# A change to a kernel

A Trainium2 kernel in raw Bass. Each change is traced through the code before it is run; then its result is given, and at the end why.

## The inputs

From the reference program:

~~~python
D_MODEL = 2048
BATCH = 1
SEQ = 256
DEPTH = 1
CHUNK = 64
N_MIXERS = 4
CONV_KERNEL = 31
LN_EPS = 1e-5
RWKV_HEAD_DIM = 64
RWKV_HEADS = D_MODEL // RWKV_HEAD_DIM
DECAY_LORA = 96
AAA_LORA = 96
GATE_LORA = 256
GN_EPS = 64e-5
SHORT_KERNEL = 3
FOX_HEAD_DIM = 128
FOX_HEADS = D_MODEL // FOX_HEAD_DIM
Q_BLOCK = 128
D_FF = 4 * D_MODEL
RMS_EPS = 1e-6
D_MIX = D_MODEL
D_POOL = D_MIX // 2
POOL_WINDOWS = (2, 4, 8, 16)
N_POOL_GROUPS = len(POOL_WINDOWS)
POOL_GROUP = D_POOL // N_POOL_GROUPS
D_ATTN = D_MIX - D_POOL
N_HEADS = 8
HEAD_DIM = D_ATTN // N_HEADS
IDX_HEADS = 16
IDX_DIM = 64
INDEXER_SCALE = (IDX_HEADS * IDX_DIM) ** -0.5
MAX_TOPK = 256
N_BUCKETS = 32
MAX_DISTANCE = 128
PEER_HEADS = 8
PEER_KEYS = 128
N_EXPERTS = PEER_KEYS * PEER_KEYS
PEER_QDIM = 256
PEER_HALF = PEER_QDIM // 2
PEER_TOPK = 16
PEER_CHUNK = 128
ALPHA = (2 * DEPTH) ** 0.25
BETA = (8 * DEPTH) ** -0.25
NEG_INF = -1e30
D_IN = sum(SPLIT_SIZES)
_drawn_inputs = setup_inputs
def setup_inputs(seed=0):
    out = dict(first_inputs(seed))
    for name, value in second_inputs(seed + 1).items():
        if name != "x":
            out[name + "_2"] = value
    return out
def setup_inputs(seed=0):
    import zlib
    import numpy as np
    out = dict(_drawn_inputs(seed))
    spreads = {}
    factors = {'norm1_g': 3.041,
     'cc_b_in': 3.117,
     'cc_ln_g': 2.944,
     'cc_ln_b': 3.298,
     'ln2_b_2': 2.79,
     'norm2_g': 3.358,
     'cc_dw_b': 3.354,
     'cc_b_out': 3.996}
    for name, (base, spread) in spreads.items():
        noise = np.random.default_rng([zlib.crc32(name.encode()), seed]).standard_normal(out[name].shape)
        drawn = base * np.exp(spread * noise) if base else spread * noise
        out[name] = __import__('jax').numpy.asarray(drawn.astype(out[name].dtype))
    for name, factor in factors.items():
        out[name] = (out[name] * factor).astype(out[name].dtype)
    return out
~~~

## The kernel

This version passes the check below. Parts that the changes do not touch are left out, as marked.

~~~python
from contextlib import ExitStack
import concourse.bass as bass
from concourse import mybir
F32 = mybir.dt.float32
F32R = mybir.dt.float32r
U32 = mybir.dt.uint32
ACT = mybir.ActivationFunctionType
ALU = mybir.AluOpType
AX = mybir.AxisListType.X
P = 128
TOK = 256
NT = TOK // P
D = 2048
KT = D // P
D_FF = 4 * D
TAPS = 31
PAD = TAPS - 1
PE_TAPS, LAST_TAPS = 2, 11
CONV_STEPS = 2 * (TAPS - PE_TAPS + 1)
LAST_STEPS = 2 * (TAPS - LAST_TAPS + 1)
LN_EPS, RMS_EPS = 1e-5, 1e-6
# ... lines 22 to 34 left out
SLOTS = PEER_HEADS * PEER_TOPK
RING = 8
DENSE = 1472
CUTS = (0, 512, 1024, DENSE)
# ... lines 39 to 42 left out
G_IN, G_OUT, G_MLP, G_PROJ, G_MIX, G_QRY, G_END = 0, 8, 12, 44, 54, 58, 62
SUBS = 8
# ... lines 45 to 47 left out
PROJ_ORDER = (8, 9, 0, 1, 4, 5, 2, 3, 6, 7)
def build(nc, a, out):
    with ExitStack() as ctx:
        def sem(name):
            return ctx.enter_context(nc.semaphore(name))
        def at(name, offset, shape, dtype=F32):
            return nc.alloc_sbuf_tensor_at(name, [shape[0], *shape[1:]], dtype, offset=offset)
        KB = 1024
        base = (nc.sbuf_base + 63) // 64 * 64
        o_x, o_t, o_ah, o_al = base, base + 16 * KB, base + 32 * KB, base + 48 * KB
        o_raw, o_hi, o_lo = base + 64 * KB, base + 96 * KB, base + 112 * KB
        o_z = base + 128 * KB
        o_c = o_z + 64 * KB
        X = at("X", o_x, [P, KT, TOK])
        T = at("T", o_t, [P, KT, TOK])
        fold = T[:, KT - 4:KT]
        A = at("A", o_ah, [P, 2, KT, TOK], F32R)
        assert o_al == o_ah + KT * TOK * 4
# ... lines 66 to 70 left out
        o = o_c + C_END * 4
        VT = at("VT", o, [P, V_END]); o += V_END * 4
        dwT = at("dwT", o, [P, KT, 32]); o += KT * 32 * 4
        mean_sb = at("mean_sb", o, [P, TOK]); o += TOK * 4
# ... lines 75 to 90 stand in the diff
        B_hi, B_lo = B[:, 0], B[:, 1]
        upad = at("upad", o_z + 48 * KB, [P, 2, PAD + TOK])
        sig = at("sig", o_z + 51 * KB, [P, 2, TOK])
        diag = at("diag", o_z + 53 * KB, [P, 2, LAST_TAPS, P])
# ... lines 95 to 100 left out
        wt = at("wt", o_z + 48 * KB, [P, KT, 144])
# ... lines 102 to 152 left out
        rows = at("rows", o_raw, [P, RING, D])
# ... lines 154 to 167 left out
        gb = at("gb", base, [P, 2, D])
        y = at("y", base + 16 * KB, [P, NT, D])
        mixed = at("mixed", base + 32 * KB, [P, NT, D])
        def psum(name):
# ... lines 172 to 177 stand in the diff
        raw_in = sems(*[f"raw_in{c}" for c in range(4)])
        hi_done, lo_done = sems("hi_done", "lo_done")
        sub_used = sem("sub_used")
        bank_done = sems(*[f"bank_done{m}" for m in range(4)])
        bank_free = sems(*[f"bank_free{m}" for m in range(4)])
        passed = sem("passed")
        consts_in, cst2_in, rows_in = sems("consts_in", "cst2_in", "rows_in")
        part_in = sems(*[f"part_in{c}" for c in range(4)])
        xsq_ok, xsc_ok = sems("xsq_ok", "xsc_ok")
        xadd_ok, ssq_ok, sum_ok, proj_ok = sems("xadd_ok", "ssq_ok", "sum_ok", "proj_ok")
        vt_ps, vt_ok, x_ps, x_ok = sems("vt_ps", "vt_ok", "x_ps", "x_ok")
        rbB_ok, brow_ps, brow_ok, brow_out = sems("rbB_ok", "brow_ps", "brow_ok", "brow_out")
        conv_step, dve_step, diag_ok, taps_ps = sems("conv_step", "dve_step", "diag_ok", "taps_ps")
        rsq_ok, hidh_ok, hid_ok = sems("rsq_ok", "hidh_ok", "hid_ok")
        NORMS = ("rms1", "lnc", "rms2", "rms3", "ln1")
        n_mean, n_meansb, n_cent, n_sq, n_var, n_eps, n_root, n_out, n_hi, n_op = (
# ... lines 194 to 200 stand in the diff
        idx_ps, idx_rel, idx_acc = sems("idx_ps", "idx_rel", "idx_acc")
        v_ps, v_ok, lg_ps, lg_ok, cen_ok, exp_ok, prob_ok = sems(
            "v_ps", "v_ok", "lg_ps", "lg_ok", "cen_ok", "exp_ok", "prob_ok")
        pT_ps, pT_ok, att_ps, att_hi, att_lo = sems("pT_ps", "pT_ok", "att_ps", "att_hi", "att_lo")
        subk_in, subT_ps, subT_ok, hn_ps, hn_ok = sems("subk_in", "subT_ps", "subT_ok", "hn_ps", "hn_ok")
        key_ps, key_ok, gcen_ok, gexp_ok, eid_ok = sems(
            "key_ps", "key_ok", "gcen_ok", "gexp_ok", "eid_ok")
        row_in = sems(*[f"row_in{j}" for j in range(RING)])
        row_used, ering_ok, dots_ok, gelu_ok, coef_ok = sems("row_used", "ering_ok", "dots_ok", "gelu_ok", "coef_ok")
        keyT_ps, keyT_ok, coefT_ps, coefT_ok, oh_ok, quad_ps, mat_ok = sems(
            "keyT_ps", "keyT_ok", "coefT_ps", "coefT_ok", "oh_ok", "quad_ps", "mat_ok")
        key_neg_ok = sem("key_neg_ok")
        vhi_ok, vlo_ok, ghi_ok, glo_ok, piece_used, vring_ok = sems(
            "vhi_ok", "vlo_ok", "ghi_ok", "glo_ok", "piece_used", "vring_ok")
        alpha_ps, rest_ok, mixed_ok = sems("alpha_ps", "rest_ok", "mixed_ok")
        gb_in, var_ok, rt_ok, y_ok, y_out = sems("gb_in", "var_ok", "rt_ok", "y_ok", "y_out")
# ... lines 217 to 238 left out
        def _(sp):
# ... lines 240 to 244 left out
            def chunk(c, view, g, G):
                sp.wait_ge(lo_done, G * SUBS + (2 * c + 2 - SUBS))
# ... lines 247 to 249 left out
            for c in range(4):
                cols = slice(c * D // 4, (c + 1) * D // 4)
                sp.dma_start(xnat[:, :, cols], a["x"][0].rearrange("(t p) d -> p t d", p=P)[:, :, cols]
                             ).then_inc(part_in[c], 16)
# ... lines 254 to 256 left out
            with sp.Fori(1, G_OUT) as g:
                for c in range(4):
                    sp.wait_ge(lo_done, g * SUBS + (2 * c + 2 - SUBS))
# ... lines 260 to 276 left out
            def value_rows(i, slot):
                sp.dma_start(v_raw[:, slot], w_v[bass.ds(i, 1)].rearrange("o p n -> (o p) n")
                             ).then_inc(part_in[slot], 16)
# ... lines 280 to 287 left out
            for i, name in enumerate(("ln2_g", "ln2_b")):
                sp.dma_start(gb[:, i, :], a[name].broadcast_to([P, D])).then_inc(gb_in, 16)
            for t in range(NT):
                for half in range(2):
                    cols = slice(half * D // 2, (half + 1) * D // 2)
                    sp.wait_ge(y_ok, 2 * t + half + 1)
                    sp.dma_start(out[0, t * P:(t + 1) * P, cols], y[:, t, cols]).then_inc(y_out, 16)
            sp.wait_ge(y_out, 2 * 16 * NT)
        @block.gpsimd
        def _(pool):
            with pool.Fori(0, G_END) as G:
                for s in range(SUBS):
                    pool.wait_ge(hi_done, G * SUBS + (s + 1))
                    nc.gpsimd.tensor_tensor(w_lo[:, s % 4], raw[:, s // 2, 2 * (s % 2):2 * (s % 2) + 2, :],
                                            w_hi[:, s % 4].bitcast(F32), ALU.subtract).then_inc(lo_done, 1)
            def gather(table, t, first, n):
                with pool.Fori(0, n // (2 * RING)) as r:
                    for half in range(2):
# ... lines 306 to 308 left out
                        pool.wait_ge(ering_ok, 2 * r + (half + 1 + first // RING))
                        for j in range(RING):
                            pool.wait_ge(row_used, (2 * r + half) * RING + (first + j + 1))
# ... lines 312 to 339 left out
            half = SLOTS // RING
# ... lines 341 to 345 left out
        def _(pe):
            def group(hi, lo, G, ready, base, step, order, hooks, both=None):
                for s in range(SUBS):
# ... lines 349 to 351 left out
                    pe.wait_ge(lo_done, G * SUBS + (s + 1))
                    for m in range(4):
                        if s == 0:
                            pe.wait_ge(bank_free[m], G + 1)
                        for k in range(2):
                            wh = w_hi[:, s % 4, k, order[m] * P:(order[m] + 1) * P]
                            wl = w_lo[:, s % 4, k, order[m] * P:(order[m] + 1) * P]
                            dst, kt = bank[m][:, 0:TOK], 2 * s + k
# ... lines 360 to 368 left out
                        if s == SUBS - 1:
                            last.then_inc(bank_done[m], 1)
                    if s < SUBS - 1:
# ... lines 372 to 377 left out
            def column_means(dst, src, ready, done):
                for k in range(KT):
                    ready(k)
                    last = nc.tensor.matmul(dst[:, 0:TOK], ones, src[:, k, :], start=(k == 0), stop=(k == KT - 1))
                last.then_inc(done, 1)
            def mean_of_sum(ready, value, done):
                pe.wait_ge(ready, value)
                nc.tensor.matmul(misc[0][:, 0:TOK], ones, tile_sum[:], start=True, stop=True).then_inc(done, 1)
            for m in range(4):
                pe.sem_inc(bank_free[m], 1)
            pe.wait_ge(consts_in, 16 * 12)
            nc.tensor.transpose(bank[0][:, 0:P], vrow[:, 0, :], ident)
            nc.tensor.transpose(bank[0][:, P:V_END], vrow[0:V_END - P, 1, :], ident[0:V_END - P, 0:V_END - P]
# ... lines 391 to 417 stand in the diff
                if h >= 4:
                    pe.wait_ge(brow_ok, h - 3)
                nc.tensor.matmul(misc[h % 4][:, 0:384], rbB[:, h, :], cst[0:BUCKETS, C_HOT:C_HOT + 384],
                                 start=True, stop=True).then_inc(brow_ps, 1)
            def taps(g, n=PE_TAPS):
                pe.wait_ge(brow_ok, HEADS)
                pe.wait_ge(diag_ok, g * (2 * PE_TAPS) + 2 * n)
                for i in range(2):
# ... lines 426 to 430 left out
                    last.then_inc(taps_ps, 1)
            with pe.Fori(1, 8) as g:
                group(A_hi, A_lo, g, n_op["rms1"], 0, 1, swap, {1: lambda: taps(g - 1)})
            taps(7, LAST_TAPS)
            pe.wait_ge(bank_free[0], 9)
            column_means(bank[0], Z, lambda k: pe.wait_ge(conv_step, CONV_STEPS * (k // 2 + 1) if k < 14 else 7 * CONV_STEPS + LAST_STEPS),
                         n_mean["lnc"])
            column_means(misc[1], T, lambda k: pe.wait_ge(n_sq["lnc"], k // 4 + 1), n_var["lnc"])
            groups(B_hi, B_lo, G_OUT, 4, n_op["lnc"], both=B)
# ... lines 440 to 447 left out
            def index_scores(b, heads):
                nk = P * (b + 1)
                per = 512 // nk
# ... lines 451 to 461 left out
            pe.wait_ge(n_out["rms3"], 2 * KT)
# ... lines 463 to 492 left out
            def logits(b, at_bank):
                nk = P * (b + 1)
                per = 512 // nk
# ... lines 496 to 546 left out
            pe.wait_ge(sum_ok, KT)
            nc.tensor.matmul(misc[0][:, 0:TOK], ones, mix_sum[:], start=True, stop=True).then_inc(n_mean["ln1"], 1)
            column_means(misc[1], T, lambda k: pe.wait_ge(n_sq["ln1"], k // 4 + 1), n_var["ln1"])
# ... lines 550 to 588 left out
            def turn_weights(t):
# ... lines 590 to 592 left out
                nc.tensor.transpose(misc[2][:, 0:P], coef[:, t, :], ident).then_inc(coefT_ps, 1)
# ... lines 594 to 622 left out
            def value_products(R, final=False):
                for u in range(4):
                    pe.wait_ge(glo_ok, 4 * R + (u + 1))
                    pe.wait_ge(vlo_ok, 4 * R + (u + 1))
                    for c in range(PIECES):
                        cols = slice(CUTS[c], CUTS[c + 1])
                        vh, vl = v_hi[u % 2][:, cols], v_lo[:, u, cols]
                        for t in range(NT):
                            dst = acc[t][c][:, 0:CUTS[c + 1] - CUTS[c]]
                            gh, gl = g_hi[:, u % 2, t, :], g_lo[:, u % 2, t, :]
                            nc.tensor.matmul(dst, gh, vh, start=False, stop=False)
                            nc.tensor.matmul(dst, gh, vl, start=False, stop=False)
                            last = nc.tensor.matmul(dst, gl, vh, start=False, stop=final and u == 3)
# ... lines 636 to 640 left out
        def _(act):
            def round_sub(G, s, raw_count):
                act.wait_ge(raw_in[s // 2], raw_count)
                if s >= 4:
                    act.wait_ge(sub_used, G * 7 + (s - 3))
                elif s == 3:
                    if not (isinstance(G, int) and G == 0):
                        act.wait_ge(bank_done[3], G)
# ... lines 649 to 656 stand in the diff
                if not last:
                    for s in range(3):
                        round_sub(G + 1, s, then)
            def landed(G):
                return (G + 9) * 16
            def squares(n, src):
                for p in range(4):
                    act.wait_ge(n_cent[n], p + 1)
                    nc.scalar.activation(T[:, 4 * p:4 * p + 4, :], src[:, 4 * p:4 * p + 4, :], ACT.Square
                                         ).then_inc(n_sq[n], 1)
            def take_root(n):
                act.wait_ge(n_eps[n], 1)
                nc.scalar.activation(root[:], rstd[:], ACT.Sqrt).then_inc(n_root[n], 1)
            def rms_tiles(n, g, base):
                for m in range(4):
                    k = 4 * g + m
                    act.wait_ge(n_out[n], k + 1)
                    nc.scalar.copy(A_hi[:, k, :], T[:, k, :]).then_inc(n_hi[n], 1)
                    if base + k >= 4:
                        act.wait_ge(ssq_ok, base + k - 3)
                    nc.scalar.activation(xsq[:, m, :], X[:, k, :], ACT.Square).then_inc(n_sq[n], 1)
            VEC = (("norm1_g", V_N1), ("norm2_g", V_N2), ("final_g", V_FIN), ("cc_b_in", V_BV), ("cc_dw_b", V_DWB),
                   ("cc_ln_g", V_LNG), ("cc_ln_b", V_LNB), ("cc_b_out", V_BOUT), ("ln1_g", V_L1G),
                   ("ln1_b", V_L1B), ("pool_scale", V_PSC))
            for name, col in VEC:
                v = a[name].rearrange("(r c) -> r c", c=P) if name == "final_g" else a[name][0].rearrange("(r c) -> r c", c=P)
# ... lines 683 to 703 stand in the diff
                for i in range(2):
                    for j in taps:
# ... lines 706 to 732 stand in the diff
            act.wait_ge(brow_ok, HEADS)
            act.dma_start(scratch.rearrange("(h p x) -> p h x", p=P, x=384), brow[:]).then_inc(brow_out, 16)
# ... lines 735 to 747 stand in the diff
                    nc.scalar.activation(T[:, k, :], Z[:, k, :], ACT.Silu, bias=VT[:, V_LNB + k:V_LNB + k + 1],
# ... lines 749 to 756 stand in the diff
                    act.wait_ge(bank_done[m], G + 1)
                    act.sem_inc(passed, 1)
                    nc.scalar.copy(fold[:, m, :], bank[m][:, TOK:2 * TOK]).then_inc(fold_ok, 1)
# ... lines 760 to 766 stand in the diff
                        nc.scalar.activation(relu[:, m, :], sq[:, m, :], ACT.Relu).then_inc(relu_ok, 1)
                    for m in range(4):
                        act.wait_ge(relu_ok, q * 16 + (4 * g + m + 1))
                        nc.scalar.activation(B_hi[:, 4 * g + m, :], relu[:, m, :], ACT.Square).then_inc(hidh_ok, 1)
                    act.wait_ge(hidh_ok, q * 16 + (4 * g + 4))
            def mlp_out(q):
                with act.Fori(0, 4) as g:
                    G = q * 8 + g + (G_MLP + 4)
                    ahead(G, landed(G), landed(G + 1))
# ... lines 776 to 779 left out
            with act.Fori(1, 3) as q:
                mlp_in(q)
                mlp_out(q)
# ... lines 783 to 790 stand in the diff
                act.wait_ge(n_op["rms3"], KT)
                act.wait_ge(n_mean["rms3"], 1)
                act.wait_ge(brow_out, 16)
# ... lines 794 to 796 left out
            def mixer_tables():
                act.dma_start(poolw[:], a["pool_w"][0].rearrange("g (c p) n -> p g c n", p=P)).then_inc(poolw_in, 16)
                for h in range(HEADS):
                    first = h * P * 384 + P - 1
                    act.dma_start(BT[:, h, :], scratch[first:first + P * 383].rearrange("(p x) -> p x", x=383)[:, 0:TOK]
                                  ).then_inc(BT_in, 16)
            def keys_twice():
                act.wait_ge(wt_in, 64)
                nc.scalar.copy(wt[:, :, 0:64], wt[:, :, 64:128]).then_inc(wt2_ok, 1)
            def tail():
                act.wait_ge(tail_ps, 1)
                act.wait_ge(n_op["rms3"], KT)
                nc.scalar.copy(kidx[:], misc[0][:, 0:TOK]).then_inc(tail_ok, 1)
                nc.scalar.mul(widx[:], misc[1][:, 0:32].rearrange("p (t h) -> p t h", t=NT), IDX_SCALE
                              ).then_inc(tail_ok, 1)
            def index_relu(first):
# ... lines 813 to 826 left out
            def values(i):
                for kb in range(NT):
                    act.wait_ge(v_ps, 2 * i + kb + 1)
                    nc.scalar.copy(vnat[:, kb, 512 * i:512 * i + 512], misc[2 + kb][:]).then_inc(v_ok, 1)
            def turned(b, before):
                for r in range(2 * (b + 1)):
                    act.wait_ge(pT_ps, before + r + 1)
                    nc.scalar.copy(pT[b][:, 4 * r:4 * r + 4, :], misc[r][:].rearrange("p (i q) -> p i q", i=4)
# ... lines 835 to 837 left out
                exponent(0)
            middles = {1: keys_twice, 2: index_relu(0), 4: mixer_tables, 9: values_and_exponent}
            after = {0: small_weights, 1: tail, 2: index_relu(4), 3: index_relu(8), 6: pool_scaled,
# ... lines 841 to 847 stand in the diff
            act.wait_ge(bank_done[3], G_MIX)
            for p in range(2):
                act.wait_ge(pm_ok, 4 * p + 4)
                nc.scalar.copy(A_hi[:, 4 * p:4 * p + 4, :], proj[:, 4 * p:4 * p + 4, :]).then_inc(pm_hi, 1)
            values(1)
            for n, (b, i) in enumerate(((1, 0), (0, 0), (1, 1), (0, 1))):
# ... lines 854 to 859 stand in the diff
            nc.scalar.copy(mean_sb[:], misc[0][:, 0:TOK]).then_inc(n_meansb["ln1"], 1)
            act.dma_start(subk[:], a["peer_subkeys"][0].rearrange("i k d -> k i d")).then_inc(subk_in, 16)
            squares("ln1", X)
            take_root("ln1")
            for p in range(4):
                act.wait_ge(n_out["ln1"], 4 * (p + 1))
                nc.scalar.copy(A_hi[:, 4 * p:4 * p + 4, :], X[:, 4 * p:4 * p + 4, :]).then_inc(n_hi["ln1"], 1)
            def subkeys():
                act.wait_ge(subT_ps, 1)
                nc.scalar.copy(subT[:], misc[0][:, 0:2 * P].rearrange("p (i k) -> p i k", i=2)).then_inc(subT_ok, 1)
            def scores(g):
                def work():
                    for t in range(NT):
                        act.wait_ge(key_ps, 2 * g + t + 1)
                        nc.scalar.copy(s_sc[t][:, 4 * g:4 * g + 4, :],
                                       misc[2 * (g % 2) + t][:].rearrange("p (i k) -> p i k", i=4)).then_inc(key_ok, 1)
                return work
            for g in range(4):
                G = G_QRY + g
                ahead(G, landed(G), landed(G + 1), last=g == 3, middle=scores(g - 1) if g else subkeys)
                for m in range(4):
                    act.wait_ge(bank_done[m], G + 1)
                    nc.scalar.copy(qh[:, 4 * g + m, :], bank[m][:, 0:TOK]).then_inc(bank_free[m], 1)
            scores(3)()
            def hot_quad(r, h):
                q, first = 2 * r + h, 8 * r + 4 * h
                act.wait_ge(quad_ps, q + 1)
                act.sem_inc(passed, 1)
                for k in range(2):
                    for i in range(4):
                        nc.scalar.activation(hot[:, h, k, i, :], cst[:, C_IOTA:C_IOTA + KEYS], ACT.Abs,
                                             bias=neg_key[:, k, bass.ds(first + i, 1)]).then_inc(oh_ok, 1)
# ... lines 892 to 897 left out
                for i in range(4):
                    nc.scalar.activation(hot[:, h, 0, i, :], hot[:, h, 0, i, :], ACT.Copy,
                                         scale=coefT[:, 0, bass.ds(first + i, 1)]).then_inc(oh_ok, 1)
# ... lines 901 to 905 left out
            def weigh(t):
                act.wait_ge(dots_ok, SLOTS // RING * (t + 1))
                nc.scalar.activation(gelu[:, t, :], dots[:, t, :], ACT.Gelu).then_inc(gelu_ok, 1)
                act.wait_ge(coefT_ps, t + 1)
                nc.scalar.copy(coefT[:, t, :], misc[2][:, 0:P]).then_inc(coefT_ok, 1)
# ... lines 911 to 913 left out
            def value_high(R, u, cols):
                if cols.start == 0:
                    act.wait_ge(part_in[u], 16 * R + 32)
                    act.wait_ge(piece_used, 12 * R + (3 * u + 2))
                nc.scalar.copy(v_hi[u % 2][:, cols], v_raw[:, u, cols]).then_inc(vhi_ok, 1)
            def weights_high(R, u):
                act.wait_ge(piece_used, 12 * R + (3 * u + 3))
                nc.scalar.copy(g_hi[:, u % 2], wmat[:, :, bass.ds(4 * R + u, 1), :]
# ... lines 922 to 932 left out
                for h in range(2):
                    weights_out(0, r, h)
                    hot_quad(r + 1, h)
# ... lines 936 to 941 stand in the diff
            value_high(0, 0, early)
            value_high(0, 0, late)
            weigh(1)
# ... lines 945 to 952 left out
                value_high(0, u, late)
            with act.Fori(1, KEYS // 4) as R:
                for u in range(4):
# ... lines 956 to 961 stand in the diff
            acc = ((bank[0], bank[1], misc[0]), (bank[2], bank[3], misc[1]))
            for t in range(NT):
                for c in range(PIECES):
                    nc.scalar.copy(mixed[:, t, CUTS[c]:CUTS[c + 1]], acc[t][c][:, 0:CUTS[c + 1] - CUTS[c]]
                                   ).then_inc(mixed_ok, 1)
                nc.scalar.copy(mixed[:, t, DENSE:D], rest[:, t, :]).then_inc(mixed_ok, 1)
            for t in range(NT):
                act.wait_ge(var_ok, t + 1)
                nc.scalar.activation(fstat[:, t, 3:4], fstat[:, t, 2:3], ACT.Sqrt).then_inc(rt_ok, 1)
        @block.vector
        def _(dve):
# ... lines 973 to 976 left out
            def reciprocal_root(n, ps, eps, done):
                dve.wait_ge(done, 1)
                V.tensor_scalar(rstd[:], ps[:, 0:TOK], eps, None, ALU.add).then_inc(n_eps[n], 1)
                dve.wait_ge(n_root[n], 1)
                step(V.reciprocal(rstd[:], root[:]))
            def low_part(n, p, src, hi, lo):
# ... lines 983 to 985 left out
            def centre(n, src):
                dve.wait_ge(n_meansb[n], 1)
                for p in range(4):
                    V.tensor_tensor(src[:, 4 * p:4 * p + 4, :], src[:, 4 * p:4 * p + 4, :],
                                    over_tiles(mean_sb[:], 4), ALU.subtract).then_inc(n_cent[n], 1)
            def rms_tiles(n, g, gain, base):
                for m in range(4):
                    k = 4 * g + m
                    V.tensor_scalar(T[:, k, :], X[:, k, :], VT[:, gain + k:gain + k + 1], None, ALU.mult
                                    ).then_inc(n_out[n], 1)
                for m in range(4):
                    k = 4 * g + m
                    dve.wait_ge(n_hi[n], k + 1)
                    V.tensor_tensor(A_lo[:, k, :], T[:, k, :], A_hi[:, k, :].bitcast(F32), ALU.subtract
# ... lines 1000 to 1002 left out
                        V.tensor_copy(tile_sum[:], xsq[:, m, :]).then_inc(ssq_ok, 1)
                    else:
                        dve.wait_ge(ssq_ok, base + k)
# ... lines 1006 to 1027 stand in the diff
                                    None, ALU.mult).then_inc(n_out["rms1"], 1)
                if r:
                    low_pair(r - 1)
            low_pair(7)
            dve.wait_ge(rows_in, 32)
            V.tensor_copy(rbB[:], rb[:].unsqueeze(2).broadcast_to([BUCKETS, HEADS, P])).then_inc(rbB_ok, 1)
            def tap(g, i, j):
                return dwT[:, bass.ds(2 * g + i, 1), j:j + 1].rearrange("p o j -> p (o j)")
            dve.wait_ge(vt_ok, 2)
            dve.wait_ge(brow_ok, HEADS)
            def convolve(g, first, steps):
                for i in range(2):
                    dve.wait_ge(bank_done[2 + i], g + 1)
                    dve.wait_ge(bank_free[i], g + 2)
                    V.scalar_tensor_tensor(upad[:, i, PAD:PAD + TOK], bank[2 + i][:, 0:TOK],
                                           VT[:, bass.ds(V_BV + i + 2 * g, 1)], sig[:, i, :], ALU.add, ALU.mult
                                           ).then_inc(bank_free[2 + i], 1)
                for n in range(steps):
                    j, i = n // 2 + first, n % 2
# ... lines 1047 to 1055 left out
                    if j < TAPS:
                        V.scalar_tensor_tensor(z if j == TAPS - 1 else partial, upad[:, i, j:j + TOK], tap(g, i, j),
                                               partial, ALU.mult, ALU.add).then_inc(conv_step, 1)
                    else:
                        dve.wait_ge(taps_ps, 2 * g + (i + 1))
                        V.tensor_tensor(z, z, misc[2 + i][:, 0:TOK], ALU.add).then_inc(conv_step, 1)
# ... lines 1062 to 1067 left out
            for p in range(4):
                V.tensor_tensor(Z[:, 4 * p:4 * p + 4, :], Z[:, 4 * p:4 * p + 4, :], over_tiles(rstd[:], 4),
                                ALU.mult).then_inc(n_out["lnc"], 1)
# ... lines 1071 to 1073 left out
            for g in range(4):
                for m in range(4):
                    k = 4 * g + m
                    dve.wait_ge(bank_done[m], G_OUT + g + 1)
                    step(V.tensor_tensor(X[:, k, :], bank[m][:, TOK:2 * TOK], X[:, k, :], ALU.add))
                    V.scalar_tensor_tensor(X[:, k, :], bank[m][:, 0:TOK], VT[:, V_BOUT + k:V_BOUT + k + 1], X[:, k, :],
                                           ALU.add, ALU.add).then_inc(bank_free[m], 1)
                for m in range(4):
                    dve.wait_ge(bank_free[m], G_OUT + g + 2)
                rms_tiles("rms2", g, V_N2, 0)
            def folded(q, G, g, late):
                for m in range(4):
                    dve.wait_ge(fold_ok, q * 32 + (16 * late + 4 * g + m + 1))
                    V.tensor_tensor(sq[:, m, :], bank[m][:, 0:TOK], fold[:, m, :], ALU.add).then_inc(bank_free[m], 1)
            def mlp_in(q):
                for g in range(4):
                    G = q * 8 + (G_MLP + g)
                    folded(q, G, g, 0)
                    for m in range(4):
                        dve.wait_ge(relu_ok, q * 16 + (4 * g + m + 1))
                        V.tensor_tensor(sq[:, m, :], relu[:, m, :], relu[:, m, :], ALU.mult).then_inc(rsq_ok, 1)
# ... lines 1095 to 1100 left out
            def mlp_out(q, last=False):
                for g in range(4):
                    G = q * 8 + (G_MLP + 4 + g)
# ... lines 1104 to 1121 left out
            def read_out(i):
                G, first = G_PROJ + i, 4 * PROJ_ORDER[i]
# ... lines 1124 to 1130 left out
            def accumulate(b, heads, fill, before=0):
                nk = P * (b + 1)
                per = 512 // nk
                for i, h in enumerate(heads):
# ... lines 1135 to 1138 left out
                    V.scalar_tensor_tensor(score[:, 0:nk], misc[n % 4][:, (i % per) * nk:(i % per + 1) * nk],
                                           widx[:, b, h:h + 1], score[:, 0:nk] if before + i else causal(b),
                                           ALU.mult, ALU.add).then_inc(idx_acc, 1)
            def causal(b):
                return cst[:, C_CAUSAL + b * TOK:C_CAUSAL + b * TOK + P * (b + 1)]
            def keep_best(b):
                nk = P * (b + 1)
                dve.wait_ge(idx_acc, IDX_HEADS * (NT - b))
                src = score
                for _ in range(TOPK // 8):
                    step(V.max(top8[:], src[:, 0:nk]))
                    step(V.match_replace(work[:, 0:nk], top8[:], src[:, 0:nk], TAKEN))
                    src = work
# ... lines 1152 to 1155 left out
            for k in range(KT):
                V.scalar_tensor_tensor(X[:, k, :], X[:, k, :], VT[:, V_FIN + k:V_FIN + k + 1], rstd[:],
                                       ALU.mult, ALU.mult).then_inc(n_out["rms3"], 1)
# ... lines 1159 to 1170 left out
            for g, w in enumerate(WINDOWS):
                v = proj[:, 2 * g:2 * g + 2, :]
                src, d = 0, 1
                step(V.tensor_copy(pbuf[:, 0, :, 16:16 + TOK], v))
                while d < w:
                    step(V.tensor_tensor(pbuf[:, 1 - src, :, 16:16 + TOK], pbuf[:, src, :, 16:16 + TOK],
                                         pbuf[:, src, :, 16 - d:16 - d + TOK], ALU.add))
                    src, d = 1 - src, 2 * d
                step(V.tensor_tensor(pbuf[:, src, :, 16:16 + TOK], pbuf[:, src, :, 16:16 + TOK],
                                     over_tiles(cst[:, C_CNT + g * TOK:C_CNT + (g + 1) * TOK], 2), ALU.mult))
                V.tensor_tensor(v, pbuf[:, src, :, 16:16 + TOK], v, ALU.subtract).then_inc(pooled_ok, 1)
# ... lines 1182 to 1186 left out
            def softmax_in(b, fills):
                nk, l = P * (b + 1), L[b][:]
                per = 512 // nk
# ... lines 1190 to 1292 left out
            def gates(t):
                g3 = gate[:, t, :].rearrange("p (h k) -> p h k", k=16)
                dve.wait_ge(gexp_ok, t + 1)
                step(V.tensor_reduce(gsum[:, t, :], g3, AX, ALU.add))
                step(V.reciprocal(gsum[:, t, :], gsum[:, t, :]))
                step(V.tensor_tensor(g3, g3, gsum[:, t, :].unsqueeze(2).broadcast_to([P, PEER_HEADS, 16]), ALU.mult))
# ... lines 1299 to 1395 left out
            for t in range(NT):
# ... lines 1397 to 1399 left out
                for half in range(2):
                    cols = slice(half * D // 2, (half + 1) * D // 2)
# ... lines 1402 to 1448 left out
~~~

## The check

Each version is built for the chip and then run in the instruction-level simulator with its race detector on. The run must end, and the outputs must be finite and agree with the reference within bounds. A version can fail by a data race, a semaphore race, a deadlock, NaN or inf, wrong values, a read of memory that it has not written, or a refusal by the build. The simulator fills memory that was never written with NaN and refuses most reads of bytes that still belong to an earlier tile.

## Change 1, to the kernel above

~~~diff
--- before.py
+++ after.py
@@ -75,16 +75,17 @@
         root = at("root", o, [P, TOK]); o += TOK * 4
         rstd = at("rstd", o, [P, TOK]); o += TOK * 4
         rb = at("rb", o, [BUCKETS, HEADS]); o += 64
+        warm = at("warm", o, [P, 8]); o += 64
         assert o <= nc.sbuf_usable_end, (o, nc.sbuf_usable_end)
         ident = cst[:, C_ID:C_ID + P]
         ones = cst[:, C_ONE:C_ONE + P]
         alpha_id = cst[:, C_ALPHA:C_ALPHA + P]
         xnat = at("xnat", o_z + 16 * KB, [P, NT, D])
         xsc = at("xsc", o_z + 32 * KB, [P, NT, D])
-        dwn = at("dwn", o_x, [32, D])
-        vrow = at("vrow", o_x + 8 * KB, [P, 2, P])
+        dwn = at("dwn", o_z + 56 * KB, [P, D // 4])
+        vrow = at("vrow", o_al + 8 * KB, [P, 2, P])
         rbB = at("rbB", o_z + 44 * KB, [BUCKETS, HEADS, P])
-        xstat = at("xstat", o_x + 13 * KB, [P, NT, 8])
+        xstat = at("xstat", o_al + 13 * KB, [P, NT, 8])
         brow = at("brow", o_z + 32 * KB, [P, HEADS, 384])
         Z = at("Z", o_z, [P, KT, TOK])
         B = at("B", o_z + 16 * KB, [P, 2, KT, TOK], F32R)
@@ -172,6 +173,7 @@
             return ctx.enter_context(nc.psum_tensor(name, [P, 512], F32))
         bank = [psum(f"bank{m}") for m in range(4)]
         misc = [psum(f"misc{m}") for m in range(4)]
+        x_banks = misc + bank[1:4] + bank[0:1]
         scratch = nc.dram_tensor("bias_rows", [HEADS * P * 384], F32).ap()
         def sems(*names):
             return [sem(n) for n in names]
@@ -194,7 +196,7 @@
             {n: sem(f"{n}_{what}") for n in NORMS if n[0] == "l" or what in ("out", "hi", "op")
              or n != "rms1" and what in ("mean", "sq", "eps", "root")}
             for what in ("mean", "meansb", "cent", "sq", "var", "eps", "root", "out", "hi", "op"))
-        silu_ok, pads_xeps_ok = sems("silu_ok", "pads_xeps_ok")
+        silu_ok, warm_xeps_ok = sems("silu_ok", "warm_xeps_ok")
         fold_ok, relu_ok = sems("fold_ok", "relu_ok")
         wt_in, wt2_ok, poolw_in, BT_in, tail_ps, tail_ok = sems("wt_in", "wt2_ok", "poolw_in", "BT_in", "tail_ps", "tail_ok")
         pooled_ok, pool_ps, pm_ok, pm_hi, mix_op = sems("pooled_ok", "pool_ps", "pm_ok", "pm_hi", "mix_op")
@@ -391,27 +393,34 @@
                                 ).then_inc(vt_ps, 1)
             def turn_taps():
                 pe.wait_ge(rows_in, 32)
-                pe.wait_ge(pads_xeps_ok, 1)
                 pe.wait_ge(n_out["rms1"], KT)
-                for k in range(KT):
-                    last = nc.tensor.transpose(misc[3][:, 32 * k:32 * k + 32], dwn[:, k * P:(k + 1) * P], ident[0:32, 0:32])
+                for b in range(4):
+                    last = nc.tensor.transpose(misc[3][:, 4 * TAPS * b:4 * TAPS * (b + 1)], dwn[0:4 * TAPS, b * P:(b + 1) * P],
+                                               ident[0:4 * TAPS, 0:4 * TAPS])
                 last.then_inc(vt_ps, 1)
-            def to_channels(src, done, free, per):
-                for r in range(KT // 2):
-                    if r >= 4:
-                        pe.wait_ge(free, per * (r - 3))
-                    for i in range(4):
-                        k, t = 2 * r + i // 2, i % 2
-                        last = nc.tensor.transpose(misc[r % 4][:, i * P:(i + 1) * P], src[:, t, k * P:(k + 1) * P], ident)
-                    last.then_inc(done, 1)
-            pe.wait_ge(xsc_ok, 2)
-            to_channels(xsc, x_ps, n_out["rms1"], 2)
+            def to_channels(src, r, dst):
+                for i in range(4):
+                    k, t = 2 * r + i // 2, i % 2
+                    last = nc.tensor.transpose(dst[:, i * P:(i + 1) * P], src[:, t, k * P:(k + 1) * P], ident)
+                last.then_inc(x_ps, 1)
+            for r in range(KT // 2):
+                pe.wait_ge(part_in[r // 2], 16)
+                if r == 7:
+                    pe.wait_ge(vt_ok, 1)
+                to_channels(xnat, r, x_banks[r])
+            for r in range(KT // 2):
+                pe.wait_ge(xsc_ok, 2 if r < 4 else 4)
+                if r < 4:
+                    pe.wait_ge(x_ok, r + 1)
+                else:
+                    pe.wait_ge(n_out["rms1"], 2 * (r - 3))
+                to_channels(xsc, r, misc[r % 4])
+            pe.wait_ge(x_ok, 8)
             pe.wait_ge(vt_ok, 1)
             swap = (2, 3, 0, 1)
             groups(A_hi, A_lo, G_IN, 1, n_op["rms1"], order=swap, hooks={6: turn_taps})
             pe.wait_ge(vt_ok, 2)
-            to_channels(xnat, x_ps, x_ok, 1)
-            pe.wait_ge(x_ok, 8)
+            pe.wait_ge(n_out["rms1"], KT)
             pe.wait_ge(cst2_in, 16)
             pe.wait_ge(rbB_ok, 1)
             for h in range(HEADS):
@@ -649,8 +658,8 @@
                 elif not (isinstance(G, int) and G == 0):
                     act.wait_ge(sub_used, G * 7 + (s - 2))
                 nc.scalar.copy(w_hi[:, s % 4], raw[:, s // 2, 2 * (s % 2):2 * (s % 2) + 2, :]).then_inc(hi_done, 1)
-            def ahead(G, now, then, last=False, middle=None):
-                for s in range(3, SUBS):
+            def ahead(G, now, then, last=False, middle=None, first=3):
+                for s in range(first, SUBS):
                     round_sub(G, s, now)
                 if middle:
                     middle()
@@ -683,21 +692,27 @@
                 act.dma_start(vrow[col % P:col % P + v.shape[0], col // P, :], v).then_inc(
                     consts_in, 16)
             act.dma_start(rb[:], a["rel_bias"]).then_inc(rows_in, 16)
-            act.wait_ge(pads_xeps_ok, 1)
-            act.dma_start(dwn[0:TAPS, :], a["cc_dw"][0]).then_inc(rows_in, 16)
+            act.dma_start(dwn[0:4 * TAPS, :], a["cc_dw"][0].rearrange("j (c n) -> (j c) n", c=4)).then_inc(rows_in, 16)
+            def load_table(function, n):
+                nc.scalar.activation(warm[:, n:n + 1], warm[:, 7:8], function)
+            act.wait_ge(warm_xeps_ok, 1)
+            load_table(ACT.Sqrt, 0)
             for c in range(4):
                 act.wait_ge(part_in[c], 16)
-                for t in range(NT):
-                    nc.scalar.activation(T[:, 8 * t + 2 * c:8 * t + 2 * c + 2, :],
-                                         xnat[:, t, 512 * c:512 * c + 512].rearrange("p (k n) -> p k n", k=2),
-                                         ACT.Square, accum_out=xstat[:, t, c:c + 1]).then_inc(xsq_ok, 1)
-            act.wait_ge(pads_xeps_ok, 2)
+                nc.scalar.activation(T[:, 2 * c:2 * c + 2, :], xnat[:, 0, 512 * c:512 * c + 512].rearrange("p (k n) -> p k n", k=2),
+                                     ACT.Square, accum_out=xstat[:, 0, c:c + 1]).then_inc(xsq_ok, 1)
+            act.wait_ge(warm_xeps_ok, 2)
             nc.scalar.activation(xstat[:, :, 6], xstat[:, :, 5], ACT.Sqrt).then_inc(xsq_ok, 1)
             act.wait_ge(vt_ps, 1)
             nc.scalar.copy(VT[:], bank[0][:, 0:V_END]).then_inc(vt_ok, 1)
-            for s in range(3):
+            for r in range(8):
+                act.wait_ge(x_ps, r + 1)
+                nc.scalar.copy(X[:, 2 * r:2 * r + 2, :], x_banks[r][:].rearrange("p (k t) -> p k t", k=2)).then_inc(x_ok, 1)
+            for s in range(2):
                 round_sub(0, s, 32)
             for r in range(8):
+                if r == 2:
+                    round_sub(0, 2, 32)
                 act.wait_ge(n_out["rms1"], 2 * r + 2)
                 nc.scalar.copy(A_hi[:, 2 * r:2 * r + 2, :], T[:, 2 * r:2 * r + 2, :]).then_inc(n_hi["rms1"], 1)
             def tap_diagonals(g, taps):
@@ -706,27 +721,26 @@
                         nc.scalar.activation(diag[:, i, j, :], ident, ACT.Copy,
                                              scale=dwT[:, bass.ds(2 * g + i, 1), j:j + 1].rearrange("p o j -> p (o j)")
                                              ).then_inc(diag_ok, 1)
-            def gates(g):
+            def sigmoids(g):
                 for i in range(2):
                     act.wait_ge(bank_done[i], g + 1)
                     act.wait_ge(bank_free[2 + i], g + 1)
                     act.sem_inc(passed, 1)
                     nc.scalar.activation(sig[:, i, :], bank[i][:, 0:TOK], ACT.Sigmoid,
                                          bias=VT[:, bass.ds(V_BG + i + 2 * g, 1)]).then_inc(bank_free[i], 1)
+            def gates(g):
+                sigmoids(g)
                 if not (isinstance(g, int) and g == 0):
                     act.wait_ge(taps_ps, 2 * g)
                     act.sem_inc(passed, 1)
                 tap_diagonals(g, range(PE_TAPS))
             def taps_in():
                 act.wait_ge(vt_ps, 2)
-                nc.scalar.copy(dwT[:], misc[3][:].rearrange("p (k j) -> p k j", j=32)).then_inc(vt_ok, 1)
+                nc.scalar.copy(dwT[:, :, 0:TAPS].rearrange("p (c b) j -> p b c j", c=4),
+                               misc[3][:, 0:16 * TAPS].rearrange("p (b j c) -> p b c j", b=4, c=4)).then_inc(vt_ok, 1)
             ahead(0, 32, 64, middle=taps_in)
             act.wait_ge(vt_ok, 2)
             gates(0)
-            for r in range(8):
-                act.wait_ge(x_ps, r + 9)
-                nc.scalar.copy(X[:, 2 * r:2 * r + 2, :], misc[r % 4][:].rearrange("p (k t) -> p k t", k=2)
-                               ).then_inc(x_ok, 1)
             for h in range(HEADS):
                 act.wait_ge(brow_ps, h + 1)
                 nc.scalar.copy(brow[:, h, :], misc[h % 4][:, 0:384]).then_inc(brow_ok, 1)
@@ -735,13 +749,20 @@
             with act.Fori(1, 7) as g:
                 ahead(g, (g + 1) * 32, (g + 2) * 32)
                 gates(g)
-            ahead(7, 8 * 32, landed(8))
-            tap_diagonals(7, range(PE_TAPS, LAST_TAPS))
-            gates(7)
+            for s in range(3, SUBS):
+                round_sub(7, s, 8 * 32)
+                if s == 3:
+                    act.wait_ge(taps_ps, 14)
+                tap_diagonals(7, range(LAST_TAPS)[(s - 3) * LAST_TAPS // 5:(s - 2) * LAST_TAPS // 5])
+            for s in range(3):
+                round_sub(8, s, landed(8))
+            sigmoids(7)
+            load_table(ACT.Sqrt, 1)
             act.wait_ge(n_mean["lnc"], 1)
             nc.scalar.copy(mean_sb[:], bank[0][:, 0:TOK]).then_inc(n_meansb["lnc"], 1)
             squares("lnc", Z)
             take_root("lnc")
+            load_table(ACT.Silu, 2)
             for p in range(4):
                 act.wait_ge(n_out["lnc"], p + 1)
                 for k in range(4 * p, 4 * p + 4):
@@ -749,8 +770,14 @@
                                          scale=VT[:, V_LNG + k:V_LNG + k + 1]).then_inc(silu_ok, 1)
                 act.wait_ge(silu_ok, 4 * (p + 1))
                 nc.scalar.copy(B_hi[:, 4 * p:4 * p + 4, :], T[:, 4 * p:4 * p + 4, :]).then_inc(n_hi["lnc"], 1)
+            MORE = 7
+            def four_more(G):
+                for s in range(3, MORE):
+                    round_sub(G, s, landed(G))
             for g in range(4):
-                ahead(G_OUT + g, landed(G_OUT + g), landed(G_OUT + g + 1))
+                G = G_OUT + g
+                ahead(G, landed(G), landed(G + 1), first=MORE if g else 3)
+                four_more(G + 1)
                 rms_tiles("rms2", g, 0)
             def fold_banks(G):
                 for m in range(4):
@@ -760,7 +787,7 @@
             def mlp_in(q):
                 for g in range(4):
                     G = q * 8 + (G_MLP + g)
-                    ahead(G, landed(G), landed(G + 1))
+                    ahead(G, landed(G), landed(G + 1), first=MORE if isinstance(q, int) and q == 0 and g == 0 else 3)
                     fold_banks(G)
                     for m in range(4):
                         act.wait_ge(bank_free[m], G + 2)
@@ -783,8 +810,9 @@
             mlp_in(3)
             for g in range(4):
                 G = G_MLP + 28 + g
-                ahead(G, landed(G), landed(G + 1))
+                ahead(G, landed(G), landed(G + 1), first=MORE if g else 3)
                 fold_banks(G)
+                four_more(G + 1)
                 rms_tiles("rms3", g, KT)
             def small_weights():
                 take_root("rms3")
@@ -841,7 +869,7 @@
                      8: lambda: exponent(1), 9: lambda: turned(1, 0)}
             for i in range(10):
                 G = G_PROJ + i
-                ahead(G, landed(G), landed(G + 1), middle=middles.get(i))
+                ahead(G, landed(G), landed(G + 1), middle=middles.get(i), first=3 if i else MORE)
                 if i in after:
                     after[i]()
             turned(0, 4)
@@ -854,6 +882,7 @@
                 act.wait_ge(att_ps, n + 1)
                 nc.scalar.copy(A_hi[:, 8 + 4 * i:12 + 4 * i, b * P:(b + 1) * P],
                                misc[n][:].rearrange("p (i q) -> p i q", i=4)).then_inc(att_hi, 1)
+            load_table(ACT.Sqrt, 3)
             with act.Fori(G_MIX, G_QRY) as G:
                 ahead(G, landed(G), landed(G + 1))
             act.wait_ge(n_mean["ln1"], 1)
@@ -936,6 +965,7 @@
             for h in range(2):
                 weights_out(0, SLOTS // RING - 1, h)
             soft(1)
+            load_table(ACT.Gelu, 4)
             act.wait_ge(keyT_ps, 2)
             nc.scalar.copy(keyT[:], misc[1][:, 0:2 * P].rearrange("p (s n) -> p s n", s=2)).then_inc(keyT_ok, 1)
             early, late = slice(0, EARLY), slice(EARLY, DENSE)
@@ -956,6 +986,7 @@
                     value_high(R, u, early)
                     weights_high(R, u)
                     value_high(R, u, late)
+            load_table(ACT.Sqrt, 5)
             act.wait_ge(piece_used, 2 * PIECES + KEYS * PIECES)
             act.wait_ge(glo_ok, KEYS)
             act.wait_ge(row_used, (NT + 2) * (SLOTS // RING) * RING + RING)
@@ -1006,22 +1037,30 @@
                         V.tensor_tensor(tile_sum[:], tile_sum[:], xsq[:, m, :], ALU.add).then_inc(ssq_ok, 1)
             dve.sem_inc(rsq_ok, 4)
             dve.sem_inc(row_used, RING)
-            V.memset(dwn[:], 0.0).then_inc(pads_xeps_ok, 1)
+            V.memset(warm[:], 1.0).then_inc(warm_xeps_ok, 1)
             step(V.memset(upad[:, :, 0:PAD], 0.0), hold=False)
+            for c in range(4):
+                dve.wait_ge(part_in[c], 16)
+                x1 = xnat[:, 1, 512 * c:512 * c + 512]
+                V.tensor_tensor_reduce(out=T[:, 8 + 2 * c:10 + 2 * c, :].rearrange("p k n -> p (k n)"), in0=x1, in1=x1, scale=1.0,
+                                       scalar=0.0, op0=ALU.mult, op1=ALU.add, accum_out=xstat[:, 1, c:c + 1]
+                                       ).then_inc(xsq_ok, 1)
             dve.wait_ge(xsq_ok, 4 * NT)
             step(V.tensor_reduce(xstat[:, :, 4], xstat[:, :, 0:4], AX, ALU.add))
-            V.tensor_scalar(xstat[:, :, 5], xstat[:, :, 4], 1.0 / D, RMS_EPS, ALU.mult, ALU.add).then_inc(pads_xeps_ok, 1)
+            V.tensor_scalar(xstat[:, :, 5], xstat[:, :, 4], 1.0 / D, RMS_EPS, ALU.mult, ALU.add).then_inc(warm_xeps_ok, 1)
             dve.wait_ge(xsq_ok, 4 * NT + 1)
             step(V.reciprocal(xstat[:, :, 7], xstat[:, :, 6]))
-            for t in range(NT):
-                V.tensor_scalar(xsc[:, t, :], xnat[:, t, :], xstat[:, t, 7:8], None, ALU.mult).then_inc(xsc_ok, 1)
+            for half in range(2):
+                cols = slice(half * D // 2, (half + 1) * D // 2)
+                for t in range(NT):
+                    V.tensor_scalar(xsc[:, t, cols], xnat[:, t, cols], xstat[:, t, 7:8], None, ALU.mult).then_inc(xsc_ok, 1)
             dve.wait_ge(vt_ok, 1)
             def low_pair(r):
                 dve.wait_ge(n_hi["rms1"], r + 1)
                 V.tensor_tensor(A_lo[:, 2 * r:2 * r + 2, :], T[:, 2 * r:2 * r + 2, :],
                                 A_hi[:, 2 * r:2 * r + 2, :].bitcast(F32), ALU.subtract).then_inc(n_op["rms1"], 1)
             for r in range(8):
-                dve.wait_ge(x_ps, r + 1)
+                dve.wait_ge(x_ps, r + 9)
                 for i in range(2):
                     k = 2 * r + i
                     V.tensor_scalar(T[:, k, :], misc[r % 4][:, i * TOK:(i + 1) * TOK], VT[:, V_N1 + k:V_N1 + k + 1],
~~~

### Trace

1. Hunks in order.
- Layout: new `warm` [P,8]; `dwn` becomes [128,512] at `o_z + 56 KB`; `vrow` moves to `o_al + 8 KB`, `xstat` to `o_al + 13 KB`.
- `x_banks` = misc0..3, bank1, bank2, bank3, bank0. `pads_xeps_ok` is renamed `warm_xeps_ok`.
- PE: `turn_taps` does four 124-row transposes into misc[3]; `xnat` is transposed first (x_ps 1..8), `xsc` second (9..16).
- ACT: `ahead` gains `first`; `dwn` DMA loses its wait; `load_table` added six times; only t=0 squared; X copies move early; `dwT` copy rearranged; group 7 written out by hand; `four_more`.
- DVE: memset of `warm` replaces memset of `dwn`; `tensor_tensor_reduce` for t=1; `xsc` in four pieces; T loop waits `x_ps` r+9.

2. Do the moved buffers collide? `dwn` is 2048 bytes a partition, o_z+56..58 KB. `diag` starts at o_z+53 KB and holds 2×11×128×4 = 11264 bytes, to o_z+64 KB, so they overlap. `dwn` is read in `turn_taps`; `diag` is first written in `gates(0)` after `act.wait_ge(vt_ok, 2)`, which follows `taps_in`, which follows `vt_ps` 2. Ordered. `xsc` ends at o_z+48 KB, `sig` at 53 KB: clear of `dwn`.
`vrow` covers `A_lo` k=8; `xstat` (64 bytes) lies in k=13. `low_pair(4)` writes k=8 after `dve.wait_ge(vt_ok, 1)`, which follows the `vrow` transposes. `low_pair(6)` writes k=13 after `x_ps` 16 or at least 15, and those transposes wait `xsc_ok` 4, the last reader of `xstat`. Both close on those waits.

3. The `xnat` transposes. r=0..3 write misc0..3, r=4..6 bank1..3, all first uses. r=7 writes bank0 after `pe.wait_ge(vt_ok, 1)`, the VT copy. That copy comes after the xstat Sqrt, which needs only `part_in` and DVE's statistics; no cycle through PE. ACT reads `x_banks[r]` after `x_ps` r+1.
The `xsc` pass: r<4 waits `xsc_ok` 2 (columns 0:1024, k=0..7, both t) and `x_ok` r+1, the X copy out of misc[r]. r=4 waits `n_out` 2, r=7 waits 8: DVE's reads for r-4. DVE waits r+9, 9 to 16. Group 0 starts after `x_ok` 8, so banks 0..3 are evacuated. The removed `to_channels(xnat…)` wait is replaced by `n_out["rms1"]` 16 before the `brow` matmuls overwrite misc, with `vt_ok` 2 for misc[3].

4. `xsq_ok`: four increments from ACT, four from DVE, waited at 8. The ninth (Sqrt) needs `warm_xeps_ok` 2, issued only after DVE passed 8. Each wait has one set of increments. `warm_xeps_ok` 1 is the memset, 2 the eps op; `step` stands between them. T scratch: ACT writes tiles 0..7, DVE 8..15, disjoint, both before `xsq_ok` 8. `tensor_tensor_reduce` has both inputs in SBUF at partition 0; the Trainium skill does not say more of it.

5. Taps layout. `dwn` row 4j+c holds columns 512c..512c+511 of tap j; rows 0:124 are written and read. Transpose b gives misc[3][p, 124b+4j+c] = dw[j, 512c+128b+p], 496 columns within one bank. Channel tile k = 4c+b, which `"p (c b) j"` with c=4 matches. `dwT[:,:,31]` is now unwritten; the printed call of `tap` runs under `if j < TAPS` and diagonals use j ≤ 10. Unread.

6. `load_table` writes `warm[:, n]`, n=0..5, each column once, and reads column 7 after `warm_xeps_ok` 1. No increments, no reader.

7. Early rounding. `round_sub(0,2)` moves behind two A_hi copies; those need `n_out` only, so `hi_done` order stays s=0,1,2,3. `four_more(G+1)` does s=3..6, and the next `ahead` starts at 7: G=8 first=3; 9..11 first=7; G=12 via `mlp_in(0)` with an int q first=7; 41..43 and 44 likewise. Counts are kept. Waits: s=3 `bank_done[3]` G+1; s=4,5,6 need `sub_used` 7(G+1)+1..3, so PE must have finished subs 0, 1, 2 of group G+1 before ACT reaches `rms_tiles`. For G=8..10 that group reads B and needs `bank_free` from DVE, given before DVE's `rms_tiles`. Fine. For g=3, group 12 reads A, built by `rms_tiles("rms2", g)`. Sub 2 reads kt 4,5, made by g=1, already done by ACT; g=3 makes k=12..15, needed at sub 6. This holds if the hidden `ready` wait (lines 349 to 351, base and step) is per sub, as `group(…, 0, 1, …)` with eight `n_op` increments suggests; the line is left out. Same for group 44 with `fold_banks` placed before `four_more`. The `raw_in` waits need `lo_done` only of earlier subs. No cycle in the printed lines.

8. `diag_ok` in group 7. Before: 28 after g=0..6, +18 +4 = 50. Now the five slices are 0:2, 2:4, 4:6, 6:8, 8:11: 22 increments, total 50 = 7×4+22. `taps_ps` 14 guards the overwrite of j=0,1; `taps(6)` is hook 1 of group 7 and needs `diag_ok` 28, already issued.

9. Does `taps(6)` now pass early increments? No: `taps_ps` 14 precedes increment 29. Does ACT block before it? `round_sub(7,3)` waits `bank_done[3]` 7 only. Clear.

10. When may `taps(7, LAST_TAPS)` now run? It waits `brow_ok` and `diag_ok` 50; further waits in lines 426 to 430 are left out. It reads `upad` of group 7 and writes misc[2+i], which DVE reads for group 6 in `V.tensor_tensor(z, z, misc[2 + i]…)`. For ordinary g, `taps(g)` sits at sub 1 of group g+1, whose sub 0 waits `bank_free[2+i]` g+2. That increment comes from the very instruction that writes `upad` for g, and DVE issues it after `convolve(g-1)`. So the printed group waits order both `upad` and misc for g=0..6. `taps(7)` has no following group: PE goes from group 7's last matmul straight to it.

11. What ordered it before? The last four `diag_ok` increments came from `gates(7)`, after `bank_done[i]` 8 and `bank_free[2+i]` 8; that is `upad` of group 6, not 7. So in the old code `diag_ok` 50 did not cover the `upad` write of group 7 either, which needs `bank_free[2+i]` 9. A value of g+2 for that must come from the left-out loop body `for i in range(2)`. Step 10's suspicion therefore rests on those lines: the diagonal count never carried this order, so the change removes nothing there. A wait on `bank_free[2+i]` g+2 also follows `convolve(6)`'s misc read on DVE, through its step chain, which is left out.

12. `sigmoids(7)` keeps both waits of `gates`; `bank_free[i]` 9 still releases DVE and `pe.wait_ge(bank_free[0], 9)`. `round_sub(8, 0..2)` precede it, needing `sub_used` 54..56 from group 7, as the replaced `ahead` did.

13. The write of `diag` j=2..10 in group 7 is a first write since `dwn`, closed in step 2. The dropped `sem_inc(passed)` has no printed waiter.

14. Weighing. No printed line yields a certain fault. The riskiest new access is `four_more(12)` and `four_more(44)`, which enter a group whose operand ACT has yet to finish; subs 0..2 read only kt 0..5, written before g=3, so it closes given per-sub readiness. Next are the A_lo overlays, closed by `vt_ok` 1 and `xsc_ok` 4, and the legality of the new reduce. The forecast is a pass.

Verdict before the run: it passes the check (chance of passing: 62 in 100).

### Result

The version passed the check. It also gave the right result on a Trainium2 chip.

## Why change 1 passed

A near version read memory that it had not written, or went out of bounds:

~~~text
RuntimeError: Attempt to read data for sbuf tensor warm_62 (id: 19) accessed memory that's uninitialized
~~~

From that version to this one:

~~~diff
--- before.py
+++ after.py
@@ -197,5 +197,5 @@
              or n != "rms1" and what in ("mean", "sq", "eps", "root")}
             for what in ("mean", "meansb", "cent", "sq", "var", "eps", "root", "out", "hi", "op"))
-        silu_ok, xeps_ok = sems("silu_ok", "xeps_ok")
+        silu_ok, warm_xeps_ok = sems("silu_ok", "warm_xeps_ok")
         fold_ok, relu_ok = sems("fold_ok", "relu_ok")
         wt_in, wt2_ok, poolw_in, BT_in, tail_ps, tail_ok = sems("wt_in", "wt2_ok", "poolw_in", "BT_in", "tail_ps", "tail_ok")
@@ -696,4 +696,5 @@
             def load_table(function, n):
                 nc.scalar.activation(warm[:, n:n + 1], warm[:, 7:8], function)
+            act.wait_ge(warm_xeps_ok, 1)
             load_table(ACT.Sqrt, 0)
             for c in range(4):
@@ -701,5 +702,5 @@
                 nc.scalar.activation(T[:, 2 * c:2 * c + 2, :], xnat[:, 0, 512 * c:512 * c + 512].rearrange("p (k n) -> p k n", k=2),
                                      ACT.Square, accum_out=xstat[:, 0, c:c + 1]).then_inc(xsq_ok, 1)
-            act.wait_ge(xeps_ok, 1)
+            act.wait_ge(warm_xeps_ok, 2)
             nc.scalar.activation(xstat[:, :, 6], xstat[:, :, 5], ACT.Sqrt).then_inc(xsq_ok, 1)
             act.wait_ge(vt_ps, 1)
@@ -1037,4 +1038,5 @@
             dve.sem_inc(rsq_ok, 4)
             dve.sem_inc(row_used, RING)
+            V.memset(warm[:], 1.0).then_inc(warm_xeps_ok, 1)
             step(V.memset(upad[:, :, 0:PAD], 0.0), hold=False)
             for c in range(4):
@@ -1046,5 +1048,5 @@
             dve.wait_ge(xsq_ok, 4 * NT)
             step(V.tensor_reduce(xstat[:, :, 4], xstat[:, :, 0:4], AX, ALU.add))
-            V.tensor_scalar(xstat[:, :, 5], xstat[:, :, 4], 1.0 / D, RMS_EPS, ALU.mult, ALU.add).then_inc(xeps_ok, 1)
+            V.tensor_scalar(xstat[:, :, 5], xstat[:, :, 4], 1.0 / D, RMS_EPS, ALU.mult, ALU.add).then_inc(warm_xeps_ok, 1)
             dve.wait_ge(xsq_ok, 4 * NT + 1)
             step(V.reciprocal(xstat[:, :, 7], xstat[:, :, 6]))
~~~

The easiest place to break was the new helper `load_table`, whose result nobody uses but which still reads an operand: `nc.scalar.activation(warm[:, n:n + 1], warm[:, 7:8], function)`. The six calls write columns 0 to 5 of `warm`; column 7 is written by `V.memset(warm[:], 1.0).then_inc(warm_xeps_ok, 1)` alone among the printed lines. `act.wait_ge(warm_xeps_ok, 1)` stands before `load_table(ACT.Sqrt, 0)`, and the five later calls follow it on ScalarE.

The near version had neither line, so nothing wrote column 7. Its message names the buffer: "sbuf tensor warm_62 (id: 19) accessed memory that's uninitialized"; it does not name the reader, but `load_table` holds the only read of `warm` in the diff. The rule comes from the check and that message: a read of unwritten memory can fail the run even when the value is discarded.

The shared semaphore needs the recount the diff makes: the memset gives 1, the `RMS_EPS` `tensor_scalar` gives 2, and the Sqrt of `xstat[:, :, 5]` waits for 2. Left at 1, that wait would be met by the memset alone (not run). The memset without the wait would leave VectorE's write and ScalarE's read unordered (not run); the Trainium skill, "Trainium Architecture — The Big Picture", says engines synchronize only through semaphores.

The trace in hindsight. Steps 4 and 6 decided it: `warm` column 7 is read after `warm_xeps_ok` 1, the `xstat` Sqrt after 2. Step 2 holds: `low_pair(6)` is issued at r=7, after `x_ps` 16, so its "at least 15" is only looser than needed. Step 9 is false in one word: `round_sub(7,3)` does not wait for `bank_done[3]` 7 "only", since it first waits for `raw_in[1]`. Steps 7 and 11 rested on left-out lines (the `ready` wait in `group`, the waits in `taps`); step 4 left `tensor_tensor_reduce` open. The pass settles all three for the simulator, and the chip run gave the right result. Step 14 ranked `four_more` riskiest; the near version failed on `warm`.

To carry over. When a change adds a dummy activation to preload a table, check that its input column is written and that a wait orders that write before the first call. If the write borrows an existing semaphore, recount the later waits on it.
